# A change to a kernel

A Trainium2 kernel in raw Bass. Each change is traced through the code before it is run; then its result is given, and at the end why.

## The inputs

From the reference program:

~~~python
D_MODEL = 1024
BATCH = 1
SEQ = 128
DEPTH = 1
DEC_BATCH = 1
DEC_SEQ = 1024
PAST_LEN = 128
GRID_W = 64
POOL_GROUPS = 4
POOL_GROUP_DIM = D_MODEL // 8
POOL_DIM = POOL_GROUPS * POOL_GROUP_DIM
POOL_WINDOWS = (2, 4, 8, 16)
DN_HEADS = 8
DN_HEAD_DIM = D_MODEL // DN_HEADS
DN_DIM = DN_HEADS * DN_HEAD_DIM
CONV_K = 5
CHUNK = 64
N_BRANCH = 2
N_EXPERTS = 16
EXPERT_DIM = D_MODEL
EC_FACTOR = 2
EPS = 1e-6
OFF_POOL = 0
OFF_Q = OFF_POOL + POOL_DIM
OFF_K = OFF_Q + DN_DIM
OFF_V = OFF_K + DN_DIM
OFF_G = OFF_V + DN_DIM
OFF_BETA = OFF_G + DN_DIM
OFF_ALPHA = OFF_BETA + 2 * DN_HEADS
OFF_MERGE = OFF_ALPHA + 2 * DN_HEADS
IN_COLS = OFF_MERGE + N_BRANCH * D_MODEL
kernel_name = "hybrid_pool_deltanet_ec_diffusion_step"
_drawn_inputs = setup_inputs
def setup_inputs(seed: int = 0) -> dict:
    key = jax.random.key(seed)
    ks = jax.random.split(key, 26)
    f32 = jnp.float32
    def nrm(k, shape, scale):
        return jax.random.normal(k, shape, f32) * scale
    st_shape = (DEC_BATCH, DEPTH, DN_HEADS, DN_HEAD_DIM, DN_HEAD_DIM)
    a_log = jnp.log(jax.random.uniform(ks[10], (DEPTH, 2, DN_HEADS), f32, 1.0, 16.0))
    dt = jax.random.uniform(ks[11], (DEPTH, 2, DN_HEADS), f32, 1e-3, 1e-1)
    dt_bias = dt + jnp.log(-jnp.expm1(-dt))
    return {
        "x_prompt": nrm(ks[0], (BATCH, SEQ, D_MODEL), 1.0),
        "x_sample": nrm(ks[1], (DEC_BATCH, DEC_SEQ, D_MODEL), 1.0),
        "state_dn_fwd": nrm(ks[2], st_shape, 0.5),
        "state_dn_bwd": nrm(ks[3], st_shape, 0.5),
        "c": nrm(ks[4], (DEC_BATCH, D_MODEL), 1.0),
        "c_ctx": nrm(ks[5], (D_MODEL,), 1.0),
        "ada_w": nrm(ks[6], (DEPTH, D_MODEL, 6 * D_MODEL), 0.02),
        "ada_b": nrm(ks[7], (DEPTH, 6 * D_MODEL), 0.02),
        "norm1_g": 1.0 + nrm(ks[8], (DEPTH, D_MODEL), 0.05),
        "norm2_g": 1.0 + nrm(ks[9], (DEPTH, D_MODEL), 0.05),
        "w_in": nrm(ks[12], (DEPTH, D_MODEL, IN_COLS), D_MODEL ** -0.5),
        "pool_w": nrm(ks[13], (DEPTH, POOL_GROUPS, POOL_GROUP_DIM, POOL_GROUP_DIM), POOL_GROUP_DIM ** -0.5),
        "pool_scale": 1.0 + nrm(ks[14], (DEPTH, POOL_DIM), 0.1),
        "pool_proj": nrm(ks[15], (DEPTH, POOL_DIM, D_MODEL), POOL_DIM ** -0.5),
        "dn_conv": nrm(ks[16], (DEPTH, CONV_K, 3 * DN_DIM), CONV_K ** -0.5),
        "dn_a_log": a_log,
        "dn_dt_bias": dt_bias,
        "dn_onorm_g": 1.0 + nrm(ks[17], (DEPTH, DN_HEAD_DIM), 0.05),
        "dn_proj": nrm(ks[18], (DEPTH, DN_DIM, D_MODEL), DN_DIM ** -0.5),
        "w_out": nrm(ks[19], (DEPTH, D_MODEL, D_MODEL), D_MODEL ** -0.5),
        "router_w": nrm(ks[20], (DEPTH, D_MODEL, N_EXPERTS), D_MODEL ** -0.5),
        "exp_w_gate": nrm(ks[21], (DEPTH, N_EXPERTS, D_MODEL, EXPERT_DIM), D_MODEL ** -0.5),
        "exp_w_up": nrm(ks[22], (DEPTH, N_EXPERTS, D_MODEL, EXPERT_DIM), D_MODEL ** -0.5),
        "exp_w_down": nrm(ks[23], (DEPTH, N_EXPERTS, EXPERT_DIM, D_MODEL), EXPERT_DIM ** -0.5),
        "final_norm_g": 1.0 + nrm(ks[24], (D_MODEL,), 0.05),
    }
def setup_inputs(seed=0):
    import zlib
    import numpy as np
    out = dict(_drawn_inputs(seed))
    spreads = {}
    factors = {'state_dn_fwd': 6.441,
     'state_dn_bwd': 5.19,
     'norm2_g': 3.198,
     'pool_scale': 2.74,
     'dn_onorm_g': 7.294}
    for name, (base, spread) in spreads.items():
        noise = np.random.default_rng([zlib.crc32(name.encode()), seed]).standard_normal(out[name].shape)
        drawn = base * np.exp(spread * noise) if base else spread * noise
        out[name] = jnp.asarray(drawn.astype(out[name].dtype))
    for name, factor in factors.items():
        out[name] = (out[name] * factor).astype(out[name].dtype)
    return out
~~~

## The kernel

This version passes the check below. Parts that the changes do not touch are left out, as marked.

~~~python
from contextlib import ExitStack
import numpy as np
import concourse.bass as bass
from concourse import mybir
ALU = mybir.AluOpType
ACT = mybir.ActivationFunctionType
F32 = mybir.dt.float32
F16 = mybir.dt.float16
U32 = mybir.dt.uint32
AX_X = mybir.AxisListType.X
P = 128
D = 1024
KD = D // P
CTX, LAT = 128, 1024
# ... lines 15 to 21 left out
TAPS = 5
PAD = TAPS // 2
# ... lines 24 to 42 left out
PW = CTX + LAT + 4 * PAD
CW = PW - 2 * PAD
LAT0 = CTX + 2 * PAD
LN_EXP = "natural_log_exp_and_others"
ROW_ADA_B, ROW_NORM1, ROW_PSCALE, ROW_ONORM, ROW_CCTX, ROW_C, ROW_NORM2 = 0, 48, 56, 60, 61, 69, 77
N_ROWS = 85
CONV_ROWS = TAPS * 3 * H
ONCE = {
    "pe": ["cols_T", "mod1_T", "bd_filled", "bd_T", "gsum_filled", "mod2_T", "gT_filled", "mod3_T", "topkT_filled"],
    "act": ["silu_c_ready", "sig_exp", "softplus_ln", "g_exp"],
    "dve": ["silu_zero", "cols_ready", "part0_ready", "modT_ready", "bdT_ready", "absz", "g_ready", "part1_ready", "gc_ready",
            "gT_ready", "part2_ready", "gate2_ready", "halo_zero", "router_zero", "topk_ready", "routes_ready"],
}
def tcol(t):
    return 0 if t == 0 else LAT0 + (t - 1) * P
def build(nc, a, out_p, out_s, out_sf, out_sb, dbg=None, stop=99):
    ctx = ExitStack()
    with ctx:
        sems = {}
        def sem(name):
            if name not in sems:
                sems[name] = ctx.enter_context(nc.semaphore(name))
            return sems[name]
        def reach(step):
            return sem(next(f"{e}_once" for e, steps in ONCE.items() if step in steps)), 1
        def at_step(step):
            e = next(e for e, steps in ONCE.items() if step in steps)
            return sem(f"{e}_once"), ONCE[e].index(step) + 1
        dve_steps = [0]
        WORDS = (nc.sbuf_usable_end - nc.sbuf_base) // 4 - 64
        arena = ctx.enter_context(nc.sbuf_tensor("arena", [P, WORDS], F32))
        banks = [ctx.enter_context(nc.psum_tensor(f"bank{i}", [P, 512], F32)) for i in range(8)]
        at_word = [0]
        def take(n):
            o = at_word[0]
            at_word[0] += n
            assert at_word[0] <= WORDS, (at_word[0], WORDS)
            return arena[:, o:o + n]
        NCG = 4
        CG = P // NCG
        mod_dram = nc.dram_tensor("mod_dram", (2, 6 * D), F32).ap()
        b_dram = nc.dram_tensor("b_dram", (H * P, T), F32).ap()
        g_dram = nc.dram_tensor("g_dram", (2 * H, T), F32).ap()
        xn_dram = nc.dram_tensor("xn_dram", (T, D), F32).ap()
        x2_dram = nc.dram_tensor("x2_dram", (T, D), F32).ap()
        side_dram = nc.dram_tensor("side_dram", (SIDE * P, T), F32).ap()
        ident, ones, tri_f, tri_b = (take(P) for _ in range(4))
        ident_h, nident_h = (take(P // 2).bitcast(F16) for _ in range(2))
        mask_words = take(2 * 7 * P)
        masks = mask_words.bitcast(U32).rearrange("p (s l c) -> p s l c", s=2, l=7)
        masks_f = mask_words.rearrange("p (s l c) -> p s l c", s=2, l=7)
        row_bits, row_moves = take(8), take(8)
        cols = take(N_ROWS)
        conv_w = take(CONV_ROWS)
        silu_c = take(KD * (P // 4))
        modT = take(2 * 48)
        amp1 = take(2 * KD)
        amp2 = take(2 * KD)
        sel4 = take(4 * H)
        small = take(32)
        eps_c, qscale_c, one_c = small[:, 0:1], small[:, 1:2], small[:, 2:3]
        tab = {n: take(NT * 2 * H).rearrange("p (t d) -> p t d", t=NT)
               for n in ("beta", "gcb", "g", "gc", "ndec", "kd", "dl", "tmp", "tmp2")}
        PERSIST = at_word[0]
        hT = take(KD * T)
        hT3 = hT.rearrange("p (k t) -> p k t", k=KD)
        BT_AT = at_word[0]
        HEADS_AT = at_word[0] + KD * T
        block = ctx.enter_context(nc.Block())
        at_word[0] = BT_AT
        w_head = [take(KD * P).rearrange("p (k n) -> p k n", k=KD) for _ in range(4)]
        raw = [take(PW) for _ in range(3)]
        qkvg = [take(PW) for _ in range(4)]
        qT, kT, vT, gateT = qkvg
        v3 = lambda x: x.rearrange("p (t c) -> p t c", t=NT)
        half = lambda: v3(take(T // 2).bitcast(F16))
        grow = [take(T) for _ in range(2)]
        dm_flat = [take(T) for _ in range(2)]
        kq_flat = [take(T) for _ in range(2)]
        dm, kq = [v3(x) for x in dm_flat], [v3(x) for x in kq_flat]
        ATTN_AT = at_word[0] - BT_AT
        EARLY = ATTN_AT - 2 * T
        attnT = [v3(take(T)) for _ in range(2)]
        ktok, vtok = v3(take(T)), v3(take(T))
        Yf = [v3(take(T)) for _ in range(2)]
        nL, nLlo = [half() for _ in range(2)], [half() for _ in range(2)]
        Xs, Ys, Zs = ([half() for _ in range(2)] for _ in range(3))
        k_next = take(PW)
        S = [[take(P) for _ in range(2)] for _ in range(2)]
        w_side = [take(KD * P).rearrange("p (k n) -> p k n", k=KD) for _ in range(2)]
        side = [take(T) for _ in range(2)]
        q_norm = take(NT)
        scan = dm_flat[0][:, 0:6 * P].rearrange("p (s d c) -> p s d c", s=3, d=2)
        orow = small[:, 8:8 + NT]
        HEADS_END = at_word[0]
        HEADS_END_MAX = HEADS_END
        at_word[0] = BT_AT + ATTN_AT
        bT3 = take(KD * T).rearrange("p (k t) -> p k t", k=KD)
        at_word[0] = BT_AT
        w_dn = [take(KD * 512).rearrange("p (k n) -> p k n", k=KD) for _ in range(2)]
        assert at_word[0] <= BT_AT + 4 * KD * P + 4 * PW
        at_word[0] = BT_AT + EARLY
        x_all = take(NT * D).rearrange("p (t d) -> p t d", t=NT)
        NSLOT = 4
        SET = 2 * D
        ada_slot = [take(SET) for _ in range(NSLOT)]
        rows_in = take(P)
        convr_in = take(P)
        ada_rows = a["ada_b"].rearrange("l (r p) -> (l r) p", p=P)
        modT3 = modT.rearrange("p (c m) -> p c m", c=2)
        cols2 = cols[:, ROW_CCTX:ROW_CCTX + 16].rearrange("p (c k) -> p c k", c=2)
        silu3 = silu_c.rearrange("p (k m) -> p k m", k=KD)
        amp3 = amp1.rearrange("p (c k) -> p c k", c=2)
        amp2T = amp2.rearrange("p (c k) -> p c k", c=2)
        N_SETS = 3
        MOD_BANK = banks[1]
        def load_ada(sp, n):
            g, k = n // KD, n % KD
            if n >= NSLOT:
                sp.wait_ge(sem("ada_used"), n - NSLOT + 1)
            sp.dma_start(ada_slot[n % NSLOT], a["ada_w"][0, k * P:(k + 1) * P, g * SET:(g + 1) * SET]).then_inc(sem(f"ada_in{n % NSLOT}"), 16)
        def sync1(sp):
            sp.dma_start(rows_in[ROW_CCTX:ROW_CCTX + KD, :], a["c_ctx"].rearrange("(r p) -> r p", p=P)).then_inc(sem("consts_in"), 16)
            sp.dma_start(rows_in[ROW_C:ROW_C + KD, :], a["c"].rearrange("b (r p) -> (b r) p", p=P)).then_inc(sem("consts_in"), 16)
            for i, name in enumerate(("ident", "ones", "tri_f", "tri_b")):
                sp.dma_start((ident, ones, tri_f, tri_b)[i], a["consts"][i]).then_inc(sem("consts_in"), 16)
            for src, row in ((ada_rows, ROW_ADA_B), (a["norm1_g"].rearrange("l (r p) -> (l r) p", p=P), ROW_NORM1),
                             (a["pool_scale"].rearrange("l (r p) -> (l r) p", p=P), ROW_PSCALE),
                             (a["dn_onorm_g"], ROW_ONORM), (a["norm2_g"].rearrange("l (r p) -> (l r) p", p=P), ROW_NORM2)):
                sp.dma_start(rows_in[row:row + src.shape[0], :], src).then_inc(sem("consts_in"), 16)
            sp.dma_start(convr_in[0:CONV_ROWS, :], a["dn_conv"].rearrange("l t (j p) -> (l t j) p", p=P)).then_inc(sem("consts_in"), 16)
            for n in range(KD):
                load_ada(sp, n)
            sp.dma_start(x_all[:, 0, :], a["x_prompt"][0]).then_inc(sem("tile_in0"), 16)
            load_w(sp, 0, 0)
            for t in range(1, NT):
                if t == 5:
                    load_w(sp, 0, 2)
                    load_w(sp, 0, 1)
                sp.dma_start(x_all[:, t, :], a["x_sample"][0, (t - 1) * P:t * P, :]).then_inc(sem(f"tile_in{t}"), 16)
            sp.dma_start(w_bd, a["w_in"][0].rearrange("(k p) n -> p k n", p=P)[:, :, OFF_BETA:OFF_MERGE]).then_inc(sem("bd_in"), 16)
            sp.dma_start(bias_rows, a["dn_dt_bias"].rearrange("l d h -> l (d h)").to_broadcast([P, 2 * H])).then_inc(sem("bd_in"), 16)
            sp.dma_start(alog_rows, a["dn_a_log"].rearrange("l d h -> l (d h)").to_broadcast([P, 2 * H])).then_inc(sem("bd_in"), 16)
            load_w(sp, 0, 3)
            sp.dma_start(masks, a["masks"].rearrange("s l p c -> p s l c")).then_inc(sem("adab_in"), 16)
            sp.wait_ge(*at_step("silu_zero"))
            for g in range(1, N_SETS):
                for j in range(NCG):
                    sp.dma_start(bias_part[g - 1][CG * j:CG * j + 2, :], a["ada_b"][:, g * SET + 512 * j:g * SET + 512 * (j + 1)].to_broadcast([2, 512])).then_inc(sem("adab_in"), 16)
            for n in range(KD, N_SETS * KD):
                load_ada(sp, n)
        N_CONSTS = 12 * 16
        def ada_set(pe, g, ks):
            for k in ks:
                n = g * KD + k
                pe.wait_ge(sem(f"ada_in{n % NSLOT}"), 16 * (n // NSLOT + 1))
                for j in range(NCG):
                    last = nc.tensor.matmul(MOD_BANK[CG * j:CG * (j + 1), 0:512], silu3[:, k, :], ada_slot[n % NSLOT][:, 512 * j:512 * (j + 1)],
                                            start=(k == 0), stop=(k == KD - 1))
                last.then_inc(sem("ada_used"), 1)
        def turn_part(pe, bank, src):
            for i in range(4):
                last = nc.tensor.transpose(bank[:, i * P:(i + 1) * P], src[:, i * P:(i + 1) * P], ident)
            return last
        def turned(bank, c):
            return bank.rearrange("p (i j m) -> p j i m", i=4, m=CG)[:, :, :, c]
        H_USES = [(0, k, 0) for k in range(KD)] + [(1, k, half_) for half_ in range(2) for k in range(KD)]
        HB = 4
        SPAN_USES = (range(0, KD), range(KD, 2 * KD), range(2 * KD, 3 * KD))
        SPAN_TILES = ((0,), (1, 2, 3, 4), (5, 6, 7, 8))
        def transpose_x(pe, span):
# ... lines 214 to 262 left out
        def pe_modulation(pe):
# ... lines 264 to 267 left out
            ada_set(pe, 0, range(KD))
# ... lines 269 to 287 left out
        def pe_decay_rows(pe):
            pe.wait_ge(*at_step("gc_ready"))
            for t in range(NT):
                last = nc.tensor.transpose(banks[2 + t // 3][0:2 * H, (t % 3) * P:(t % 3 + 1) * P], tab["gc"][:, t, :], ident)
            last.then_inc(*reach("gT_filled"))
# ... lines 293 to 331 left out
        def dve1(dve):
# ... lines 333 to 344 left out
            for r in raw:
                nc.vector.memset(r[:, 0:PAD], 0.0)
                nc.vector.memset(r[:, PAD + CTX:LAT0 + PAD], 0.0)
                nc.vector.memset(r[:, PW - PAD:PW], 0.0)
            dve.wait_ge(sem("ada_used"), KD)
# ... lines 350 to 398 left out
            dve.wait_ge(sem("ada_used"), (g + 1) * KD)
# ... lines 400 to 479 left out
                    pe.wait_ge(sem("pj_drained"), place - 2)
# ... lines 481 to 507 left out
            nc.scalar.activation(dst, bank[:, 0:n], ACT.Copy).then_inc(sem("pj_drained"), 1)
# ... lines 509 to 515 left out
            sp.wait_ge(sem("pj_drained"), unit_at(h, name))
# ... lines 517 to 722 left out
        def body_act(act, h, last_h=False):
# ... lines 724 to 727 left out
            def silu(j):
                act.wait_ge(sem("conv_done"), 3 * h + CONV_TURN.index(j))
                alone(act)
                for n, at in ((CTX, 0), (LAT, LAT0)):
                    last = nc.scalar.activation(qkvg[j][:, at:at + n], (k_next if j == 1 else qkvg[j])[:, at:at + n], ACT.Silu)
# ... lines 733 to 834 left out
            act.wait_ge(sem("pj_drained"), unit_at(h, "g2"))
# ... lines 836 to 840 left out
        conv_to = (qT, k_next, vT)
        def conv_tap(dve, h, j, tap):
            if tap == 0:
                name = ("q2", "k2", "v2")[j]
                dve.wait_ge(sem("pj_drained"), FIRST.index(name) + 1 if isinstance(h, int) and h == 0 else unit_at(h - 1, name))
            else:
                dve.wait_ge(sem("tap_done"), h * (3 * (TAPS - 1)) + (CONV_TURN.index(j) - 1) * (TAPS - 1) + tap)
            w = conv_w[:, bass.ds(tap * 3 * H + j * H + h, 1)]
            if tap == 0:
                ins = nc.vector.tensor_scalar(conv_to[j][:, 0:CW], raw[j][:, 0:CW], w, None, ALU.mult)
            else:
                ins = nc.vector.scalar_tensor_tensor(conv_to[j][:, 0:CW], raw[j][:, tap:tap + CW], w, conv_to[j][:, 0:CW], ALU.mult, ALU.add)
            ins.then_inc(sem("tap_done" if tap < TAPS - 1 else "conv_done"), 1)
        def body_dve(dve, h, last_h=False):
# ... lines 855 to 891 left out
            for lv, b in enumerate(LEVELS):
# ... lines 893 to 919 left out
                if not last_h and lv > 0:
                    conv_tap(dve, h + 1, 0, lv - 1)
# ... lines 922 to 946 left out
            taps = [(j, tap) for j in (2, 1) for tap in range(TAPS)]
            def tap():
                if not last_h:
                    conv_tap(dve, h + 1, *taps.pop(0))
            remainder(1)
            tap()
            state(0)
            tap()
            state(1)
            for t in range(2, NT):
                remainder(t)
                tap()
                state(t)
            if not last_h:
                conv_tap(dve, h + 1, 1, TAPS - 1)
            dve.wait_ge(sem("o_squared"), h + 1)
            nc.vector.tensor_reduce(orow, kq[1], AX_X, ALU.add).then_inc(sem("o_sumsq"), 1)
            dve.wait_ge(sem("o_rstd"), h + 1)
            nc.vector.tensor_tensor(kq[0], kq[0], orow.unsqueeze(2).to_broadcast([P, NT, P]), ALU.mult).then_inc(sem("o_normed"), 1)
            on = cols[:, ROW_ONORM:ROW_ONORM + 1]
            b_out = bT3[:, H - 1, :] if last_h else kq_flat[1]
            dve.wait_ge(sem("gate_ready"), h + 1)
            for g in range(3):
                filled(dve, h, 0, "oT", g)
                if g == 0:
                    nc.vector.scalar_tensor_tensor(b_out[:, 0:P], TRI[0][0][:, 0:P], on, gateT[:, 0:P], ALU.mult, ALU.mult)
                    nc.vector.scalar_tensor_tensor(b_out[:, P:3 * P], TRI[0][0][:, P:3 * P], on, gateT[:, LAT0:LAT0 + 2 * P], ALU.mult, ALU.mult).then_inc(sem("drained0_dve"), 1)
                else:
                    at = tcol(3 * g)
                    nc.vector.scalar_tensor_tensor(b_out[:, 3 * g * P:(3 * g + 3) * P], TRI[0][g][:, 0:3 * P], on, gateT[:, at:at + 3 * P], ALU.mult, ALU.mult).then_inc(sem("drained0_dve"), 1)
            nc.vector.memset(small[:, 5:6], 0.0).then_inc(sem("b_ready"), 1)
            nc.vector.memset(small[:, 3:4], 0.0).then_inc(sem("scan_done"), 1)
        def dve_masks(dve):
            dve.wait_ge(sem("adab_in"), 16 * (2 * NCG + 1))
            nc.vector.memset(row_bits[:, 7:8], 0.0)
            step(dve, nc.vector.tensor_reduce(row_bits[:, 0:7], masks[:, 0, :, :], AX_X, ALU.max))
            nc.vector.tensor_tensor(row_moves[:, 0:6], row_bits[:, 1:7], row_bits[:, 2:8], ALU.not_equal)
            step(dve, nc.vector.tensor_tensor(masks[:, 0, 1:7, :], masks[:, 0, 1:7, :], masks[:, 1, 1:7, :], ALU.max))
            nc.vector.tensor_tensor(masks_f[:, 1, 1, :], masks[:, 1, 0, :], masks[:, 0, 0, :], ALU.subtract)
            step(dve, nc.vector.tensor_tensor(masks_f[:, 1, 2, :], masks[:, 1, 0, :], masks[:, 0, 0, :], ALU.add))
            step(dve, nc.vector.scalar_tensor_tensor(masks_f[:, 0, 0, :], masks_f[:, 1, 1, :], row_bits[:, 1:2], masks[:, 0, 0, :], ALU.mult, ALU.add))
            nc.vector.tensor_tensor(masks_f[:, 1, 0, :], masks_f[:, 1, 2, :], masks_f[:, 0, 0, :], ALU.subtract)
        def dve4_first(dve):
            dve.wait_ge(sem("mod_saved"), 16 * (NCG // 2))
            dve.wait_ge(sem("g_saved"), 16)
            nc.vector.memset(small[:, 3:4], 0.0).then_inc(sem("scan_done"), 1)
        def body_pool(pool, h):
            for d in range(2):
                sgn = 1 - 2 * d
                pool.wait_ge(sem("decay_exp"), 2 * h + d + 1)
                alone(pool)
                nc.gpsimd.affine_select(out=dm[d], in_=dm[d], compare_op=ALU.is_ge, fill=0.0, base=0,
                                        pattern=[[0, NT], [sgn, P]], channel_multiplier=-sgn).then_inc(sem("decay_masked"), 1)
            for d in range(2):
                for g in range(3):
                    pool.wait_ge(sem("X_init"), 6 * h + 6)
                    alone(pool)
                    nc.gpsimd.affine_select(out=Yf[d][:, 3 * g:3 * g + 3, :], in_=Yf[d][:, 3 * g:3 * g + 3, :], compare_op=ALU.not_equal, fill=-1.0, base=0,
                                            pattern=[[0, 3], [-1, P]], channel_multiplier=1).then_inc(sem("nl_masked"), 1)
            all_drained(pool, h, 1, "kq")
            for d in range(2):
                pool.wait_ge(sem("up_changed"), changed(h, 1 + 2 * d, 2))
                pool.wait_ge(sem("nL_ready"), 6 * h + 3 * d + 3)
                nc.gpsimd.tensor_tensor(nLlo[d], Yf[d], nL[d], ALU.subtract).then_inc(sem("nLlo_ready"), 1)
                pool.wait_ge(sem("up_changed"), changed(h, 2 + 2 * d, 2))
                pool.wait_ge(sem("decay_masked"), 2 * h + d + 1)
                nc.gpsimd.tensor_tensor(attnT[d], kq[1], dm[d], ALU.mult).then_inc(sem("attn_ready"), 1)
            for d in range(2):
                pool.wait_ge(sem(f"o_drained{d}"), (h + 1) * NT)
            nc.gpsimd.tensor_tensor(kq[0], kq[0], kq[1], ALU.add).then_inc(sem("o_added"), 1)
            pool.wait_ge(sem("o_added"), h + 1)
            nc.gpsimd.tensor_tensor(kq[1], kq[0], kq[0], ALU.mult).then_inc(sem("o_squared"), 1)
        def prologue_pe(pe):
            units = projections(pe, 0, FIRST)
            def unit():
                for _ in range(KD):
                    next(units)
            pe_modulation(pe)
            transpose_x(pe, 0)
            h_drained(pe, KD)
            unit()
            transpose_x(pe, 1)
            h_drained(pe, 2 * KD)
            unit()
            unit()
            unit()
            ada_set(pe, 1, range(0, 3))
            unit()
            unit()
            transpose_x(pe, 2)
            h_drained(pe, 3 * KD)
            pe_beta_alpha(pe)
            ada_set(pe, 1, range(3, 6))
            unit()
            pe_token_columns(pe)
            ada_set(pe, 1, range(6, 8))
# ... lines 1043 to 1052 stand in the diff
                for name in names:
                    evac_unit(act, 0, FIRST, name)
            act1(act)
            norm1_act(act, 0)
            modulate_act(act, 0)
            norm1_act(act, 1)
            evacs("q0")
            modulate_act(act, 1)
            norm1_act(act, 2)
            evacs("q1", "v0", "v1", "k0", "k1")
            modulate_act(act, 2)
            evacs("q2")
            act_beta(act)
            act_softplus(act)
            evacs("v2")
            act_decays(act)
            evacs("k2")
        def prologue_dve(dve):
            dve1(dve)
            norm1_dve(dve, 0)
            modulate_dve(dve, 0)
            norm1_dve(dve, 1)
            modulate_dve(dve, 1)
            norm1_dve(dve, 2)
# ... lines 1077 to 1096 stand in the diff
        @block.sync
        def _(sp):
            sync1(sp)
            sync3(sp)
            if stop >= 4:
                sync4(sp)
            from_later["sync"](sp)
        @block.tensor
        def _(pe):
            prologue_pe(pe)
            if stop >= 4:
                with pe.Fori(0, H - 1) as h:
                    body_pe(pe, h)
                body_pe(pe, H - 1, True)
            from_later["tensor"](pe)
        @block.scalar
        def _(act):
            prologue_act(act)
            if stop >= 4:
                with act.Fori(0, H - 1) as h:
                    body_act(act, h)
                body_act(act, H - 1, True)
            from_later["scalar"](act)
        @block.vector
        def _(dve):
            prologue_dve(dve)
            if stop >= 4:
                with dve.Fori(0, H - 1) as h:
                    body_dve(dve, h)
                body_dve(dve, H - 1, True)
            from_later["vector"](dve)
        @block.gpsimd
        def _(pool):
            if stop >= 4:
                with pool.Fori(0, H) as h:
                    body_pool(pool, h)
            from_later["gpsimd"](pool)
def later(nc, a, v, out_p, out_s, dbg, stop):
    dve_steps = v["dve_steps"]
    alone, reach, at_step = v["alone"], v["reach"], v["at_step"]
    sem, take, at_word, banks, arena = v["sem"], v["take"], v["at_word"], v["banks"], v["arena"]
    ident, cols, modT3, small, eps_c = v["ident"], v["cols"], v["modT3"], v["small"], v["eps_c"]
    hT3, sel4, NCG, CG, amp2T = v["hT3"], v["sel4"], v["NCG"], v["CG"], v["amp2T"]
    bT3, w_dn = v["bT3"], v["w_dn"]
    HEADS_END, BT_AT, PERSIST = v["HEADS_END"], v["BT_AT"], v["PERSIST"]
    mod_dram, xn_dram, x2_dram, side_dram = v["mod_dram"], v["xn_dram"], v["x2_dram"], v["side_dram"]
    COLS = ((0, CTX), (CTX, 512), (CTX + 512, 512))
    OPEN_AT = BT_AT + 2 * KD * 512
    BT_FROM = BT_AT + v["ATTN_AT"]
    BACK_AT = BT_FROM + KD * T
    at_word[0] = PERSIST
    mixT = take(KD * T)
    mixT3 = mixT.rearrange("p (k t) -> p k t", k=KD)
    assert at_word[0] <= BT_AT
    at_word[0] = OPEN_AT
    u, inv, mean = take(T), take(T), take(T)
    HALO = WINDOWS[-1] // 2
    GWP, GHP = GRID_W + 2 * HALO, GRID_H + 2 * HALO
    colpad = take(GRID_H * GWP).rearrange("p (r c) -> p r c", r=GRID_H)
    rowpad = take(GHP * GRID_W).rearrange("p (r c) -> p r c", r=GHP)
    partial = [take(GHP * GRID_W) for _ in range(2)]
    colbuf = [colpad] + [x[:, 0:GRID_H * GWP].rearrange("p (r c) -> p r c", r=GRID_H) for x in partial]
    rowbuf = [rowpad] + [x.rearrange("p (r c) -> p r c", r=GHP) for x in partial]
    assert at_word[0] <= BT_FROM
    at_word[0] = OPEN_AT
    w_outs = take(KD * D).rearrange("p (k n) -> p k n", k=KD)
    assert at_word[0] <= BT_FROM
    NL = 4
    at_word[0] = BACK_AT
    sg = [take(T) for _ in range(NL)]
    p4 = take(NG * T).rearrange("p (g t) -> p g t", g=NG)
    ctxbuf = [take(CTX + 2 * HALO) for _ in range(3)]
    pool_w = take(NG * P).rearrange("p (g n) -> p g n", g=NG)
    router = take(KD * CG).rearrange("p (k e) -> p k e", k=KD)
    assert BACK_AT + 4 * T <= HEADS_END - 2 * T - 2 * KD * P - 4 * P
    at_word[0] = BT_AT
    w_pp = take(NG * D).rearrange("p (g n) -> p g n", g=NG)
    NTC = 3
    CH = T // NTC
    RING = 4
# ... lines 1177 to 1899 left out
~~~

## The check

Each version is built for the chip and then run in the instruction-level simulator with its race detector on. The run must end, and the outputs must be finite and agree with the reference within bounds. A version can fail by a data race, a semaphore race, a deadlock, NaN or inf, wrong values, a read of memory that it has not written, or a refusal by the build. The simulator fills memory that was never written with NaN and refuses most reads of bytes that still belong to an earlier tile.

## Change 1, to the kernel above

~~~diff
--- before.py
+++ after.py
@@ -1043,10 +1043,10 @@
             unit()
             pe_decay_sums(pe)
             pe_shift2(pe)
-            ada_set(pe, 2, range(0, 3))
+            ada_set(pe, 2, range(0, 4))
+            pe_decay_rows(pe)
             unit()
-            pe_decay_rows(pe)
-            ada_set(pe, 2, range(3, 8))
+            ada_set(pe, 2, range(4, 8))
             pe_gate2(pe)
         def prologue_act(act):
             def evacs(*names):
@@ -1077,20 +1077,24 @@
             modulate_dve(dve, 2)
             dve_beta_alpha(dve)
             dve_masks(dve)
+            taps = [(j, tap) for j in (0, 2, 1) for tap in range(TAPS)]
+            def convolve(n):
+                for _ in range(n):
+                    conv_tap(dve, 0, *taps.pop(0))
+            convolve(2)
             dve_beta(dve)
             dve_decay(dve)
             dve_part(dve, 1)
+            convolve(2)
             dve_decay_sums(dve)
             dve_shift2(dve)
-            for tap in range(TAPS):
-                conv_tap(dve, 0, 0, tap)
+            convolve(2)
             dve_decay_rows(dve)
-            for tap in range(TAPS):
-                conv_tap(dve, 0, 2, tap)
+            convolve(6)
             dve_part(dve, 2)
+            convolve(2)
             dve_gate2(dve)
-            for tap in range(TAPS):
-                conv_tap(dve, 0, 1, tap)
+            convolve(1)
             dve4_first(dve)
         RES = dict(locals())
         from_later = later(nc, a, RES, out_p, out_s, dbg, stop)
~~~

### Trace

1. The diff, hunk by hunk.
- `prologue_pe`: the first piece of `ada_set(pe, 2, ...)` grows from k=0..2 to k=0..3. It touches MOD_BANK (`banks[1]`), `ada_slot`, `ada_in*` and `ada_used`.
- `prologue_pe`: `pe_decay_rows` (banks 2, 3 and 4, wait on `gc_ready`, increment for `gT_filled`) moves in front of the last `unit()`.
- `prologue_pe`: the second piece shrinks to k=4..7 and now follows that `unit()`.
- `prologue_dve`: three loops of five `conv_tap` calls become one list, q (j=0), v (j=2), k (j=1), consumed by `convolve(n)` at six places. It touches `raw`, `qT`, `vT`, `k_next`, `tap_done`, `conv_done` and waits on `pj_drained`.

2. Are all taps issued once, in order? The counts are 2+2+2+6+2+1 = 15, and the list has 3*5 = 15 entries. The order 0, 2, 1 is that of the old loops. For q, taps 1 to 4 wait on `tap_done` at `(CONV_TURN.index(j) - 1) * (TAPS - 1) + tap`. The definition of `CONV_TURN` is left out, but the order of increments is unchanged, so these thresholds mean what they meant before. The count closes.

3. Which taps fall where:
- after `dve_masks`: q0, q1
- after `dve_part(dve, 1)`: q2, q3
- after `dve_shift2`: q4, v0
- after `dve_decay_rows`: v1, v2, v3, v4, k0, k1
- after `dve_part(dve, 2)`: k2, k3
- after `dve_gate2`: k4.

Here the digit is the tap index. So two taps of k now stand in front of `dve_part(dve, 2)`, where all five used to follow `dve_gate2`.

4. Can the moved waits form a cycle? The evacuations run q0, q1, v0, v1, k0, k1, q2, v2, k2, so the tap-0 waits come to `pj_drained` 7, 8 and 9 if FIRST has that order; its definition is left out. The q2 evacuation follows `modulate_act(act, 2)`, whose DVE partner `modulate_dve(dve, 2)` precedes `convolve(2)`. PE reaches the q2 unit after `pe_beta_alpha`, and `dve_beta_alpha` is also before the convolution. No printed line makes q2 depend on `dve_beta`.

5. For v0, threshold 8: PE issues the v2 unit before `pe_decay_sums`, and ACT evacuates it after `act_softplus`. The DVE steps those names suggest, `dve_beta` and `dve_decay`, stand before v0. For k0, threshold 9: PE does `pe_decay_rows` after `gc_ready`, which `dve_decay_sums` should give, then the k2 unit. ACT evacuates it after `act_decays`. Neither printed order puts `dve_part(dve, 2)` in front of that, so k0 can proceed. No cycle is visible; the bodies of the ACT steps are left out.

6. Do the once-counters keep their numbering? PE's list has `gsum_filled`, `mod2_T`, `gT_filled`, `mod3_T`; the new PE order is sums, shift2, rows, gate2. DVE's has `part1_ready`, `gc_ready`, `gT_ready`, `part2_ready`, `gate2_ready`; its calls keep that order. `conv_tap` increments only `tap_done` and `conv_done`. This closes.

7. Does the k2 projection now collide with the decay rows in banks 2 to 4? The projections' bank choice is left out. `pe_decay_rows` waits only on `gc_ready`, and formerly it was issued right behind the k2 unit, whose evacuation nothing printed forces first. A k2 bank among 2, 3, 4 would have been overwritten there, so the passing version points to a separate bank. This stays unproved but unlikely.

8. Does the split of set 2 keep its DMA chain alive? `load_ada` for n=19 waits `ada_used` >= 16, all of sets 0 and 1, which PE has issued by then. For n=20 it is 17, for n=22 it is 19, for n=23 it is 20. PE increments 17 to 20 with k=0..3 before `pe_decay_rows`. So loads up to n=23 can be issued while PE stands at `gc_ready` or at the k2 unit. The chain closes.

9. What memory do the early k taps write? `conv_to = (qT, k_next, vT)`, so j=1 writes `k_next[:, 0:CW]`. `k_next` is not beside `qT` and `vT`: it is taken much later, behind `Zs`. Question: does it share words with something of the prologue still alive? The prologue buffers restart with `at_word[0] = BT_AT + EARLY` where `EARLY = ATTN_AT - 2 * T`.

10. Offsets in words from BT_AT + EARLY, with T = 128 + 1024 = 1152 and NT = 9 (T's definition is left out, but CTX, LAT and the tiles give it):
- kq_flat: 2T, ending at ATTN_AT
- attnT 2T, ktok and vtok 2T, Yf 2T
- nL and nLlo: four halves of T/2, 2T
- Xs, Ys, Zs: six halves, 3T
- `k_next` starts at 13T = 14976. PW = 128 + 1024 + 8 = 1160 and CW = 1156, so a tap writes 14976..16131.

The prologue side:
- `x_all`: 9 * 1024 = 9216, words 0..9215
- `ada_slot[0]` 9216..11263, `[1]` 11264..13311, `[2]` 13312..15359, `[3]` 15360..17407.

So `k_next` covers the last 384 words of `ada_slot[2]` and the first 772 written words of `ada_slot[3]`.

11. Who still uses those slots when k0 runs? Set 2 has n=16..23; n=22 is in slot 2 and n=23 in slot 3. The DMAs are issued after `ada_used` 19 and 20. PE reads them in `ada_set(pe, 2, range(4, 8))`, which comes after the k2 `unit()`. The columns are `ada_slot[n % NSLOT][:, 512 * j:512 * (j + 1)]`: j=3 of slot 2 covers columns 1536..2047, including the overlapped 1664..2047; j=0 and j=1 of slot 3 cover the overlapped columns 0..771.

12. Does anything order k0 after those reads? Its wait is `pj_drained` for k2, an event upstream of `ada_set(..., range(4, 8))`. The preceding `dve_decay_rows` depends on `gT_filled`, earlier still. The wait that would cover it, `dve.wait_ge(sem("ada_used"), (g + 1) * KD)` = 24, sits in the part routine, and `dve_part(dve, 2)` now comes after k0 and k1. The tap-to-tap wait on `tap_done` concerns DVE only. The old order put all k taps behind that wait. PE and DVE are independent engines that need a semaphore, as the Trainium skill's architecture overview states, and the DMA of n=22 or n=23 is likewise unordered with the DVE write.

13. Are q and v taps safe in their new places? `qT` and `vT` lie in `qkvg`, below EARLY, so neither meets `x_all` nor the slots. Only the k taps cross the boundary.

14. Ranking. No deadlock is visible, and the counters hold. The certain fault is k0 writing `k_next` over `ada_slot[2]` and `ada_slot[3]` with no order against either the loads or the matmul reads of n=22 and n=23. Depending on timing the modulation values may also be wrong, but the unordered accesses themselves are reported by the race detector first. The forecast is a data race in SBUF.

Verdict before the run: it fails with a data race (chance of passing: 3 in 100).

### Result

The version failed with a data race.

~~~text
RaceCondition: Single-core race (core 0)
WRITE(arena) without proper synchronization with prior op READ(arena) which is PE instruction #291, but this WRITE is only synchronized with PE instructions through #279.
Prior Instruction I-924 :  PE Matmult out=[dt.float32@bank1_set+49152:[[512, 32], [1, 512]]] in=[dt.float32@arena_set+45285:[[53157, 128], [1, 512]], dt.float32@arena_set+2845:[[53157, 128], [1, 32]]] start_tensor_calc=False stop_tensor_calc=False tile_size=(128, 32) tile_position=(0, 96)  update:S[ada_used]++1
Current Instruction I-6037 : DVE TensorScalarPtr wait:S[pj_drained]>=9 out=[dt.float32@arena_set+45413:[[53157, 128], [1, 1156]]] in=[dt.float32@arena_set+18869:[[53157, 128], [1, 1156]], dt.float32@arena_set+2541:[[53157, 128], [1, 1]]] op0=AluOpType.mult reverse0=False op1=AluOpType.bypass reverse1=False apply_transpose=False is_tensor_scalar_addr=False is_scalar_tensor_tensor=False is_tensor_tensor_scan=False negate_second_output=False  update:S[tap_done]++1
~~~

## Trying a fix

Step 12 found it: the write from 45413, behind `pj_drained` 9, is k0 into `k_next`; PE #291, at 45285, is j=3 of n=22, twelve matmuls past #279. The k taps must follow the `ada_used` 24 wait, likely inside `dve_part(dve, 2)`; q and v may stay.

~~~diff
--- before.py
+++ after.py
@@ -1091,7 +1091,7 @@
             convolve(2)
             dve_decay_rows(dve)
-            convolve(6)
+            convolve(4)
             dve_part(dve, 2)
-            convolve(2)
+            convolve(4)
             dve_gate2(dve)
             convolve(1)
~~~

The first four taps finish v; k0 to k3 then follow the wait for all 24 uses of the slots, which also covers the loads that PE awaited. The total stays 2+2+2+4+4+1 = 15, in the same order, so `tap_done` keeps its meaning. Four k taps now precede `dve_gate2`; a left-out buffer under `k_next` still in use there is the remaining risk, but the printed layout shows none. Chance of passing: 90 in 100.

The patched version passed the check.

The run confirms that the k taps behind `dve_part(dve, 2)` pass; that its left-out body holds the wait remains likely, and the patched version was not run on a chip. The patch cures the fault by order and keeps the overlap in the arena. It gives up k0 and k1 ahead of that part; an `ada_used` wait for `N_SETS * KD` before k0 would be another place.

## Why change 1 failed

Engines are ordered only through semaphores, as the Trainium skill's architecture overview says: words that a matmul still has to read may be written again only after a semaphore wait that covers that read, through its own increment or through that of an instruction ordered after it. Before the change, all five k taps stood behind `dve_part(dve, 2)` and `dve_gate2`. A chip could be harmed: the matmul could read tap results in place of `ada_w` values, its moving operand (not run).

The trace in hindsight. The forecast was right. Steps 9 to 12 decided it, and the message bears out the overlap with slot 2.

Step 12 placed `ada_used` >= 24 in the part routine, whose body is left out; the race shows that no earlier wait covers the read, and the patched version passes with the k taps behind `dve_part(dve, 2)`. Steps 4, 5 and 7 rested on left-out lines. The message's `pj_drained` >= 9 settles k0's threshold.

The unordered loads of n=22 and n=23, also named in step 12, are not in the message.

To carry over. When writes move earlier past a wait, work out each destination's word range against every buffer laid over the same arena, and find the semaphore waits that order every earlier read and write of each overlap before the moved write.
